# A change to a kernel

A Trainium2 kernel in Tile for eight cores. Each change is traced through the code before it is run; then its result is given, and at the end why.

## The inputs

From the reference program:

~~~python
D_MODEL = 1024
BATCH = 1
SEQ = 512
DEPTH = 2
D_MIX = D_MODEL
CHUNK = 128
A_GROUPS = 4
A_WIDTH = D_MIX // 4
A_HEAD = A_WIDTH // A_GROUPS
B_GROUPS = 4
B_WIDTH = D_MIX // 4
CONV_W = 3
C_HEADS = 4
C_WIDTH = D_MIX // 2
C_HEAD = C_WIDTH // C_HEADS
ROPE_BASE = 10000.0
D_PROJ = 2 * A_WIDTH + 3 * B_WIDTH + 4 * C_WIDTH
D_FF = 2816
MACARON = 0.5
EPS = 1e-6
kernel_name = "hybrid_gmlp_shortconv_retention_macaron"
_drawn_inputs = setup_float32
def setup_float32(seed: int = 0) -> dict:
    key = jax.random.key(0)
    ks = jax.random.split(key, 18)
    f32 = jnp.float32
    def w(k, shape, fan_in):
        return jax.random.normal(k, shape, f32) * (fan_in ** -0.5)
    def gain(k, shape):
        return 1.0 + 0.1 * jax.random.normal(k, shape, f32)
    return {
        "x": jax.random.normal(ks[0], (BATCH, SEQ, D_MODEL), f32),
        "ffn1_norm": gain(ks[1], (DEPTH, D_MODEL)),
        "ffn1_w_gate": w(ks[2], (DEPTH, D_MODEL, D_FF), D_MODEL),
        "ffn1_w_up": w(ks[3], (DEPTH, D_MODEL, D_FF), D_MODEL),
        "ffn1_w_down": w(ks[4], (DEPTH, D_FF, D_MODEL), D_FF),
        "mix_norm": gain(ks[5], (DEPTH, D_MODEL)),
        "w_in": w(ks[6], (DEPTH, D_MODEL, D_PROJ), D_MODEL),
        "gmlp_v_norm": gain(ks[7], (DEPTH, A_WIDTH)),
        "gmlp_w_s": w(ks[8], (DEPTH, A_GROUPS, CHUNK, CHUNK), CHUNK),
        "gmlp_b_s": 1.0 + 0.1 * jax.random.normal(ks[9], (DEPTH, A_GROUPS, CHUNK), f32),
        "conv_w": w(ks[10], (DEPTH, CONV_W, B_WIDTH), CONV_W),
        "ret_gn": gain(ks[11], (DEPTH, C_WIDTH)),
        "w_out": w(ks[12], (DEPTH, D_MIX, D_MODEL), D_MIX),
        "ffn2_norm": gain(ks[13], (DEPTH, D_MODEL)),
        "ffn2_w_gate": w(ks[14], (DEPTH, D_MODEL, D_FF), D_MODEL),
        "ffn2_w_up": w(ks[15], (DEPTH, D_MODEL, D_FF), D_MODEL),
        "ffn2_w_down": w(ks[16], (DEPTH, D_FF, D_MODEL), D_FF),
        "final_norm": gain(ks[17], (D_MODEL,)),
    }
def setup_float32(seed=0):
    import zlib
    import numpy as np
    out = dict(_drawn_inputs(seed))
    spreads = {}
    factors = {}
    for name, (base, spread) in spreads.items():
        noise = np.random.default_rng([zlib.crc32(name.encode()), seed]).standard_normal(out[name].shape)
        drawn = base * np.exp(spread * noise) if base else spread * noise
        out[name] = __import__('jax').numpy.asarray(drawn.astype(out[name].dtype))
    for name, factor in factors.items():
        out[name] = (out[name] * factor).astype(out[name].dtype)
    return out
def setup_inputs():
    return {k: jnp.asarray(v).astype(jnp.bfloat16) for k, v in setup_float32(0).items()}
~~~

## The kernel

This version passes the check below. Parts that the changes do not touch are left out, as marked.

~~~python
import contextlib
import math
import ml_dtypes
import numpy as np
import concourse.bass as bass
from concourse import mybir
BF = mybir.dt.bfloat16
F32 = mybir.dt.float32
ALU = mybir.AluOpType
ACT = mybir.ActivationFunctionType
SYNC = mybir.DependencyInfo(mybir.DependencyClass.Sync, mybir.DependencyReason.DATA)
NCORE = 8
S, D, FF = 512, 1024, 2816
FL = FF // NCORE
DEPTH = 2
NCH = 4
KT = D // 128
EPS = 1e-6
# ... lines 19 to 29 left out
def _consts():
    ident = np.eye(128, dtype=np.float64)
# ... lines 32 to 54 left out
    one = np.ones((128, 1))
    first = np.concatenate([ident, sel, 0.5 * sel, one], axis=1)
# ... lines 57 to 62 left out
def _const_f32():
# ... lines 64 to 66 left out
    neghalf = np.full((128, 1), -0.5)
# ... lines 68 to 101 left out
RAW = (0, 1, 2, 4, 5)
SPLIT = (0, 1, 2, 3)
# ... lines 104 to 111 left out
class Bank:
    def __init__(self, cls, shape, dtype):
        self.cls, self.shape, self.dtype = cls, shape, dtype
        self.left, self.t, self.idx, self.end, self.used = 0, None, None, 0.0, {}
# ... lines 116 to 118 left out
class Sched:
    def __init__(self):
        self.nodes = []
        self.ctx = ("init", 0)
    def add(self, eng, dur, deps, fn=None, banks=(), chain=True, tmin=0.0, stage=None, kind=None):
        n = Node()
        n.kind = kind or eng
        n.ctx = self.ctx
        n.eng, n.dur, n.fn, n.banks, n.chain, n.tmin, n.stage = eng, dur, fn, banks, chain, tmin, stage
        n.deps = [d for d in deps if d is not None]
        n.succ, n.end, n.start, n.idx = [], None, None, len(self.nodes)
        for d in n.deps:
            d.succ.append(n)
        for b in banks:
            b.left += 1
        self.nodes.append(n)
        return n
    def run(self, classes, alloc):
# ... lines 137 to 163 left out
        while left:
# ... lines 165 to 191 left out
            if pick is None:
# ... lines 193 to 196 left out
                for n in order:
                    if n.start is None and any(b.idx is not None for b in n.banks):
                        print("READY held", n.fn.__qualname__, n.stage, [(d.fn.__qualname__ if d.fn else None, d.start) for d in n.deps])
            assert pick is not None, "schedule deadlock"
            t, n = pick
            if n.eng == "PE" and self.fill_after.end is not None:
                f = max(free_t.get("PE", 0.0), self.fill_after.end + 1.0)
# ... lines 204 to 219 left out
            if n.fn is not None:
# ... lines 221 to 223 left out
                print("NODE", eng_map[n.eng], round(n.start, 3), round(n.end, 3), n.fn.__qualname__.split(">.")[-2][:-2] if False else n.fn.__qualname__.replace("kernel.<locals>.", ""), q0, q1, n.stage)
# ... lines 225 to 229 left out
                if not s.pending:
                    ready.setdefault(s.eng, []).append(s)
            left -= 1
        return max(n.end for n in order)
def kernel(tc, ins, outs):
    nc = tc.nc
# ... lines 236 to 242 stand in the diff
    ca_d = nc.inline_tensor(ca_np, name="const_a")
    cb_d = nc.inline_tensor(cb_np, name="const_b")
    cc_d = nc.inline_tensor(cc_np, name="const_core")
    with contextlib.ExitStack() as es:
        cst = es.enter_context(tc.sbuf_pool(name="cst", bufs=1))
        wts = es.enter_context(tc.sbuf_pool(name="wts", bufs=1))
        wff = es.enter_context(tc.sbuf_pool(name="wff", bufs=3))
        xch = es.enter_context(tc.sbuf_pool(name="xch", bufs=1))
        xrp = es.enter_context(tc.sbuf_pool(name="xrp", bufs=2))
        act = es.enter_context(tc.sbuf_pool(name="act", bufs=1))
        CLASSES = {"mm": 3, "dn": 2, "sm": 3}
# ... lines 254 to 258 left out
        es.enter_context(tc.manual_schedule(engines={EN.PE, EN.Activation, EN.DVE, EN.Pool, EN.SP}))
        sc = Sched()
        sc.rank = main_rank
        add = sc.add
        ca = cst.tile([128, ca_np.shape[1]], BF, name="ca")
        cb = cst.tile([128, cb_np.shape[1]], BF, name="cb")
        neghalf_t = cst.tile([128, 1], F32, name="neghalf")
        cc = cst.tile([128, 132], F32, name="cc")
        ident = ca[:, 0:128]
        sel1 = ca[:, 128:144]
        selh = ca[:, 144:160]
        ones_b = ca[:, 160:161]
        shift = [cb[:, 0:128], cb[:, 128:256], ident]
        halo = [cb[:, 256:384], cb[:, 384:512]]
        csn = cb[:, 512:1024].rearrange("p (c n f) -> p c n f", c=2, n=NCH)
        neghalf = neghalf_t[:]
        decay = cc[:, 0:128]
# ... lines 276 to 282 stand in the diff
        win = [wts.tile([128, KT, PW], BF, name=f"win{l}") for l in range(DEPTH)]
        wout = [wts.tile([128, D], BF, name=f"wout{l}") for l in range(DEPTH)]
        wsn = [cst.tile([128, 128], BF, name=f"wsn{l}") for l in range(DEPTH)]
        wsT = [cst.tile([128, 128], BF, name=f"wsT{l}") for l in range(DEPTH)]
        bsc = [cst.tile([128, 1], BF, name=f"bsc{l}") for l in range(DEPTH)]
        bsh = [cst.tile([128, 1], F32, name=f"bsh{l}") for l in range(DEPTH)]
        vgB = [cst.tile([128, 32], BF, name=f"vgB{l}") for l in range(DEPTH)]
        cwB = [cst.tile([128, 3, 32], BF, name=f"cwB{l}") for l in range(DEPTH)]
        gnc = [cst.tile([128, 1], BF, name=f"gnc{l}") for l in range(DEPTH)]
# ... lines 292 to 300 stand in the diff
            def fn():
                d = (nc.sync if eng == SP else nc.scalar).dma_start(out=o_() if callable(o_) else o_, in_=i_)
                if paced and last_mm[0] is not None:
                    tc.add_manual_dep(d.ins, last_mm[0].ins.name, SYNC, reason="pace")
            s = add(eng, 0.4 if eng == SP else 0.1, list(deps) + all_loads[-8:-7], fn, tmin=tmin)
            all_loads.append(add(DMA, kb / 331.0, [s], kind="LP" if paced else "LD"))
            return all_loads[-1]
        ld = {}
        W = {}
        def ffn_loads(l, f, after=None, tmin=0.0, gap=0.0, mid=None):
            key = (l, f)
            def get(i):
                def g():
                    if key not in W:
                        W[key] = (
                            wff.tile([128, KT, 2, FL], BF, name="wgu"),
                            wff.tile([128, 3, D], BF, name="wd"),
                        )
                    return W[key][i]
                return g
            paced = tmin > 0.0
            out = []
            t = [tmin]
            def one(o_, i_, kb):
                out.append(load(o_, i_, kb, after or (), t[0], paced))
                t[0] += gap
            step = 2 if paced else 4
            for k in range(0, KT, step):
                for i, nm in enumerate(("gate", "up")):
                    src = ins[f"{f}_w_{nm}"][l].rearrange("(k p) f -> p k f", p=128)
                    one((lambda i=i, k=k: get(0)()[:, k:k + step, i, :]), src[:, k:k + step, :], 90 * step)
            if mid:
                mid()
            src = ins[f"{f}_w_down"][l]
            one(lambda: get(1)()[:, 0, :], src[0:128, :], 262)
            one(lambda: get(1)()[:, 1, :], src[128:256, :], 262)
# ... lines 337 to 350 stand in the diff
        def mix_win_load(l, deps=(), tmin=0.0, paced=False):
            def get():
                if wraw[l] is None:
                    wraw[l] = wts.tile([128, 3328], BF, name="wraw")
                return wraw[l]
            out = []
            npc = 2
            w_ = 3328 // npc
            for j in range(npc):
                out.append(load((lambda j=j: get()[:, j * w_:(j + 1) * w_]),
                                ins["w_in"][l, :, j * w_:(j + 1) * w_], 852 / npc, deps, tmin + j * 1.5, paced))
            ld["win", l] = out
        def mix_small_loads(l, tmin=0.0, paced=False):
            out = []
            def one(o_, i_, kb):
                out.append(load(o_, i_, kb, (), tmin, paced))
            one(wsn[l][:], ins["gmlp_w_s"][l, bass.ds(hd, 1)].rearrange("o t s -> (o t) s"), 64)
            one(bsc[l][:], ins["gmlp_b_s"][l, bass.ds(hd, 1)].rearrange("o (t u) -> (o t) u", u=1), 16)
            one(vgB[l][:], ins["gmlp_v_norm"][l:l + 1, bass.ds(pid * 32, 32)].to_broadcast([128, 32]), 32)
            one(gnc[l][64:128, :], ins["ret_gn"][l, bass.ds(pid * 64, 64)].rearrange("(p u) -> p u", u=1), 16)
            one(cwB[l][:], ins["conv_w"][l:l + 1, :, bass.ds(pid * 32, 32)].to_broadcast([128, 3, 32]), 96)
            one(wout[l][0:32, :], ins["w_out"][l, bass.ds(pid * 32, 32), :], 64)
            one(wout[l][32:64, :], ins["w_out"][l, bass.ds(pid * 32 + 256, 32), :], 64)
            one(wout[l][64:128, :], ins["w_out"][l, bass.ds(pid * 64 + 512, 64), :], 128)
            ld["small", l] = out
        coll = [None]
        sem_i = [0]
        def exchange(out_ap, in_ap, **kw):
            s_ = coll[0].sems[sem_i[0]]
            sem_i[0] += 1
            inc = coll[0].remote_dma_broadcast_einops(out_ap, in_ap, remote_sem=s_, **kw)
            coll[0].wait_inc(s_, inc, acquire=[out_ap])
        def add_exchange(deps, fn, kb=262):
            tr = add(POOL, 0.12, deps, fn)
            return add(DMA, 0.73 * kb / 262, [tr])
        def mix_win_stage(l, eng):
            def parts():
# ... lines 388 to 414 left out
            for i, sz in enumerate(sizes):
                ne = nc.vector if eng == DVE else nc.gpsimd
                dur = 0.07 + sz / 3840.0 if eng == DVE else 0.06 + sz / 1000.0
                def fn(i=i, ne=ne):
                    o_, i_, _ = parts()[i]
                    ne.tensor_copy(o_, i_)
                done.append(add(eng, dur, ld["win", l], fn, chain=False))
            ld["winx", l] = [add_exchange(
                done, (lambda c=c: exchange(win[l][:, :, c:c + 320], wst[l][:, :, c:c + 320],
                                            rearrange="R p S c -> S p R c")), 655) for c in (0, 320)]
        def mix_small_prep(l):
            bk = Bank("sm", [128, 128], BF)
            tmp = cst.tile([128, 128], BF, name=f"wstmp{l}")
            a = add(PE, 0.1, [ld["small", l][0], ld["ca"]],
                    lambda: nc.tensor.transpose(bk.t[:], wsn[l][:], ident), [bk])
            b_ = add(ACTE, 0.16, [a], lambda: nc.scalar.mul(tmp[:], bk.t[:], 0.5), [bk])
            c = add(POOL, 0.3, [b_], lambda: nc.gpsimd.affine_select(
                out=wsT[l][:], in_=tmp[:], pattern=[[1, 128]], compare_op=ALU.is_ge,
                fill=0.0, base=0, channel_multiplier=-1))
            d = add(DVE, 0.07, [ld["small", l][1]],
                    lambda: nc.vector.tensor_scalar(bsh[l][:], bsc[l][:], 0.5, None, ALU.mult))
            e = add(DVE, 0.07, [ld["small", l][3]],
                    lambda: nc.vector.tensor_copy(gnf[l][64:128, :], gnc[l][64:128, :]))
            f = add(DVE, 0.4, [e, ld["small", l][7]], lambda: nc.vector.tensor_scalar(
                wout[l][64:128, :], wout[l][64:128, :], gnf[l][64:128, :], None, ALU.mult))
            ld["prep", l] = [c, d, f] + ld["small", l]
# ... lines 441 to 448 stand in the diff
            def tr():
                for i in range(i0, i1):
                    nc.tensor.transpose(bk.t[:, i - i0, :], g8[:, i, :], ident[0:8, 0:8])
            p_ = add(PE, 0.06 * (i1 - i0), deps + [ld["ca"]], tr, [bk])
            return add(DVE, 0.1, [p_], lambda: nc.vector.tensor_copy(gT[:, i0:i1, :], bk.t[:]), [bk])
        gain0_n = gains(0, 2, [ld["g0"]])
        gainf_n = add(DVE, 0.07, [gain0_n], lambda: nc.vector.tensor_copy(gTf[:], gT[:, 0, :]))
        xready = {}
# ... lines 457 to 463 stand in the diff
            sc.ctx = ("init", n)
            T = {}
            def sq():
                T["junk"] = act.tile([128, D], BF, name="junk", tag=f"ob{n}")
                T["ss"] = tile("ss", [128, 1], F32, n)
                nc.scalar.activation(T["junk"][:], xs[n][:], ACT.Square, accum_out=T["ss"][:])
            a = add(ACTE, 1.04, [ld["x", n]], sq)
            def ms():
                T["ms"] = tile("ms", [128, 1], F32, n)
                nc.vector.tensor_scalar(T["ms"][:], T["ss"][:], 1.0 / D, EPS, ALU.mult, ALU.add)
            b = add(DVE, 0.07, [a], ms)
            def rs():
                rs0[n] = tile("rs", [128, 1], F32, n)
                nc.gpsimd.tensor_tensor(rs0[n][:], T["ms"][:], neghalf, ALU.pow)
            c = add(POOL, 0.51, [b, nh_n], rs)
            rready[0, n] = [c]
            evs = []
            for q in range(4):
                bk = Bank("dn" if n == 0 and q >= 2 else "sm", [128, 2, 128], BF)
                def tr(q=q, bk=bk):
                    for k in range(2):
                        o = (2 * q + k) * 128
                        nc.tensor.transpose(bk.t[:, k, :], xs[n][:, o:o + 128], ident)
                e = add(PE, 0.2, [ld["x", n], ld["ca"]], tr, [bk])
                def ev(q=q, bk=bk):
                    if q < 3:
                        nc.vector.tensor_tensor(
                            xT0[n][:, 2 * q:2 * q + 2, :], bk.t[:],
                            gT[:, 0, 2 * q:2 * q + 2].unsqueeze(2).to_broadcast([128, 2, 128]), ALU.mult)
                    else:
                        for k in range(2):
                            nc.scalar.activation(xT0[n][:, 2 * q + k, :], bk.t[:, k, :], ACT.Copy,
# ... lines 496 to 514 stand in the diff
            last_mm[0] = nc.tensor.matmul(*a, **k)
        def ffn(b, n, l, f):
            T = {}
            stage = ("main", b, n)
            woven = (b, n) == (0, 0)
            bx = Bank("mm", [128, 2, 96], F32)
            bg = Bank("mm", [128, 2, 128], F32)
            bu = Bank("mm", [128, 2, 128], F32)
            first = list(xready[b, n])
            pcs = ld[l, f]["gu"]
            q_ = len(pcs) // 2
            def g_x(k0):
                def fn():
                    w = W[l, f][0]
                    for k in range(k0, k0 + 2):
                        mm(bx.t[:], xT_k(b, n, k), w[:, k, :, 256:352], start=(k == 0), stop=(k == KT - 1))
                return fn
            def g_w(bk, wi, j, k0):
                def fn():
                    w = W[l, f][0]
                    for k in range(k0, k0 + 4):
                        mm(bk.t[:, j, :], w[:, k, wi, j * 128:(j + 1) * 128], xT_k(b, n, k),
                           start=(k == 0 and (j == 0 or not woven)), stop=(k == KT - 1 and (j == 1 or not woven)))
                return fn
            def wblock(bk, wi, prev):
                for j in range(2):
                    for k0 in (0, 4):
                        prev = [add(PE, 0.268, prev + pcs[0:(k0 // 4 + 1) * q_], g_w(bk, wi, j, k0), [bk],
                                    chain=False, stage=stage)]
                return prev
            def xblock(prev):
                for k0 in range(0, KT, 2):
                    prev = [add(PE, 0.2, prev + pcs[0:(k0 // 4 + 1) * q_], g_x(k0), [bx], chain=False, stage=stage)]
                return prev
            if woven:
                halves = {}
                p_ = first
                for h_ in range(2):
# ... lines 553 to 555 left out
                    for wi, bk_ in ((0, bg), (1, bu)):
                        for j in range(2):
                            p_ = [add(PE, 0.268, p_ + pcs[0:(h_ + 1) * q_], g_w(bk_, wi, j, 4 * h_), [bk_],
                                      chain=False, stage=stage)]
# ... lines 560 to 584 left out
            else:
# ... lines 586 to 595 left out
                rB = add(ACTE, 0.16, [rbm], f_rB, [bR])
                def f_gs():
                    T["gs"] = tile("gs", [128, 2, 128], F32, n)
                    nc.vector.tensor_tensor(T["gs"][:], bg.t[:], T["rB"][:].unsqueeze(1).to_broadcast([128, 2, 128]),
                                            ALU.mult)
                gs = add(DVE, 0.335, pg + [rB], f_gs, [bg])
                sg = add(ACTE, 0.31, [gs], silu)
            pu = pu0 if woven else wblock(bu, 1, pg)
            hh = add(DVE, 0.335, pu + [sg], lambda: nc.vector.tensor_tensor(
                get_h()[:, 0:2, :], T["sg"][:], bu.t[:], ALU.mult), [bu])
# ... lines 606 to 608 left out
            d = ld[l, f]["d"]
            partial_out(b, n, (2, 0, 1), lhs, {2: [h2, d[2]], 0: [hh, d[0]], 1: [hh, d[1]]}, False,
                        (lambda: rs_ap(b, n)) if b in RAW else None, rready.get((b, n), []))
        def partial_out(b, n, ks, lhs, kdeps, whole, scale=None, sdeps=()):
# ... lines 613 to 615 left out
            for j in range(2):
                bk = Bank("dn", [128, 512], F32)
                prev = []
                for i, kk in enumerate(ks):
                    def fn(j=j, i=i, kk=kk, bk=bk):
                        a, w = lhs(kk)
                        mm(bk.t[:], a, w[:, j * 512:(j + 1) * 512], start=(i == 0), stop=(i == len(ks) - 1))
                    prev = [add(PE, 0.265, prev + kdeps[kk], fn, [bk])]
                def cp(o, w, e, j=j, bk=bk):
                    def fn():
                        if "ob" not in T:
                            T["ob"] = act.tile([128, D], BF, name=f"ob{n}", tag=f"ob{n}")
                        dst, src = T["ob"][:, j * 512 + o:j * 512 + o + w], bk.t[:, o:o + w]
                        if scale is None:
                            nc.vector.tensor_copy(dst, src) if e == DVE else nc.scalar.copy(dst, src)
                        elif e == DVE:
                            nc.vector.tensor_scalar(dst, src, scale(), None, ALU.mult)
                        else:
# ... lines 634 to 640 stand in the diff
                    xs_.append(add_exchange(cps, lambda j=j: exchange(
                        recv[n][:, j * 512:(j + 1) * 512], T["ob"][:, j * 512:(j + 1) * 512],
                        rearrange="R (S a) f -> S (R a) f"), 131))
                    cps = []
            if not xs_:
                xs_.append(add_exchange(cps, lambda: exchange(recv[n][:], T["ob"][:], rearrange="R (S a) f -> S (R a) f")))
            reduce_norm(b, n, xs_)
        carry = {}
        def mixer(b, n, l):
            T = {}
            stage = ("main", b, n)
            b1 = Bank("mm", [128, 256], F32)
            b2 = Bank("mm", [128, 384], F32)
            first = list(xready[b, n]) + ld["winx", l]
            def group(bk, c0, c1, k0):
                def fn():
                    lh = xTg[n][:].rearrange("p R k r -> p (R k r)").rearrange("p (r k) -> p r k", k=KT)
                    for k in range(k0, k0 + 2):
                        mm(bk.t[:], lh[:, :, k], win[l][:, k, c0:c1], start=(k == 0), stop=(k == KT - 1))
                return fn
            pq = first
            for k0 in range(0, KT, 2):
                pq = [add(PE, 0.265, pq, group(b1, 0, 256, k0), [b1], chain=False, stage=stage)]
            pv = pq
            for k0 in range(0, KT, 2):
                pv = [add(PE, 0.395, pv, group(b2, 256, 640, k0), [b2], chain=False, stage=stage)]
            raw = b in RAW
            rs_ = rsg[b % 2][n][:] if raw else 1.0
            rr = rready.get((b, n), [])
# ... lines 670 to 673 left out
            qk = add(ACTE, 0.265 + ap, pq + rr, f_qk, [b1])
            def f_t12():
                T["t12"] = tile("t12", [128, 2, 4, 64], BF, n)
                nc.vector.tensor_tensor(T["t12"][:], T["qk"][:].unsqueeze(1).to_broadcast([128, 2, 4, 64]),
                                        csn[:, :, n, :].unsqueeze(2).to_broadcast([128, 2, 4, 64]), ALU.mult)
            t12 = add(DVE, 0.337, [qk, ld["cb"]], f_t12)
# ... lines 680 to 686 left out
            def f_vb():
                T["vb"] = tile("vb", [128, 128], BF, n)
                nc.scalar.activation(T["vb"][:], b2.t[:, 0:128], ACT.Copy, scale=rs_)
            vb = add(ACTE, 0.16 + ap, pv + rr, f_vb, [b2])
# ... lines 691 to 693 left out
            sgg = add(ACTE, 0.11 + ap, pv + rr, f_sg, [b2])
            def f_ab():
                T["ab"] = tile("ab", [128, 192], BF, n)
                nc.scalar.activation(T["ab"][:], b2.t[:, 192:384], ACT.Copy, scale=rs_)
            ab = add(ACTE, 0.215 + ap, pv + rr, f_ab, [b2])
            def f_x2():
                T["x2"] = tile("x2", [128, 96], BF, n)
                nc.scalar.activation(T["x2"][:], T["ab"][:, 0:96], ACT.Square, scale=math.sqrt(0.044715))
            x2 = add(ACTE, 0.173, [ab], f_x2)
            bT = Bank("sm", [128, 2, 128], BF)
            def f_tr():
                for q in range(2):
                    nc.tensor.transpose(bT.t[:, q, :], T["rot"][:, q, :, :], ident)
            tr = add(PE, 0.14, [rot], f_tr, [bT])
# ... lines 708 to 710 left out
            qkT = add(ACTE, 0.265, [tr], f_qkT, [bT])
            bS = Bank("sm", [128, 128], F32)
            scr = add(PE, 0.07, [qkT], lambda: nc.tensor.matmul(
                bS.t[:], T["qkT"][:, 1, :], T["qkT"][:, 0, :], start=True, stop=True), [bS])
            def f_scm():
                T["scm"] = tile("scm", [128, 128], BF, n)
                nc.vector.tensor_tensor(T["scm"][:], bS.t[:], decay, ALU.mult)
            scm = add(DVE, 0.2, [scr, ld["cc"]], f_scm, [bS])
            kvn = None
            prev = carry.get((b, n - 1))
            if n < NCH - 1:
# ... lines 722 to 728 stand in the diff
                def f_sf():
                    T["sf"] = tile("sf", [128, 128], BF, n)
                    if n == 0:
                        nc.vector.tensor_copy(T["sf"][:], bK.t[:])
                    else:
                        nc.vector.scalar_tensor_tensor(T["sf"][:], prev["T"]["sf"][:], gamc, bK.t[:], ALU.mult, ALU.add)
                sf = add(DVE, 0.2 if n == 0 else 0.265, [kv, ld["cc"]] + ([prev["sf"]] if n else []), f_sf, [bK])
                kvn = (sf, sf)
            bR = Bank("sm", [128, 128], F32)
            def f_pr():
                nc.tensor.matmul(bR.t[:], T["scm"][:], T["vb"][:], start=True, stop=(n == 0))
                if n > 0:
                    nc.tensor.matmul(bR.t[:], T["qkT"][:, 0, :], prev["T"]["sf"][:], start=False, stop=True)
            pr = add(PE, 0.14, [scm, vb] + ([prev["sb"]] if n else []), f_pr, [bR])
            def f_st():
                T["st"] = tile("st", [128, 6], F32, n)
                nc.vector.bn_stats(T["st"][:], bR.t[:])
            def f_mv():
                T["mv"] = tile("mv", [128, 2], F32, n)
# ... lines 748 to 754 stand in the diff
            def f_yt():
                T["yt"] = tile("yt", [128, 64], F32, n)
                nc.vector.scalar_tensor_tensor(T["yt"][:], bR.t[:, 0:64], T["mv"][:, 0:1], T["sgg"][:],
                                               ALU.subtract, ALU.mult)
            def get_y():
                if "y" not in T:
                    T["y"] = tile("y", [128, 128], BF, n)
                return T["y"]
            def f_yc():
# ... lines 764 to 773 stand in the diff
            def f_t4():
                T["t4"] = tile("t4", [128, 96], BF, n)
                nc.vector.scalar_tensor_tensor(T["t4"][:], T["x2"][:], 1.0, T["ab"][:, 0:96], ALU.add, ALU.mult)
            def f_z3():
                T["z3"] = tile("z3", [128, 3, 32], BF, n)
                nc.gpsimd.tensor_tensor(T["z3"][:], T["z"][:].unsqueeze(1).to_broadcast([128, 3, 32]), cwB[l][:], ALU.mult)
# ... lines 780 to 782 left out
            def f_z2():
                T["z2"] = tile("z2", [128, 96], F32, n)
                nc.vector.scalar_tensor_tensor(T["z2"][:], T["th"][:], 1.0, T["ab"][:, 0:96], ALU.add, ALU.mult)
            def f_st2():
                T["st2"] = tile("st2", [128, 6], F32, n)
                nc.vector.bn_stats(T["st2"][:], T["z2"][:, 32:96])
            def f_mv2():
                T["mv2"] = tile("mv2", [128, 2], F32, n)
# ... lines 791 to 797 stand in the diff
            def f_vn():
                T["vn"] = tile("vn", [128, 32], F32, n)
                nc.vector.scalar_tensor_tensor(T["vn"][:], T["z2"][:, 32:64], T["mv2"][:, 0:1], vgB[l][:],
                                               ALU.subtract, ALU.mult)
# ... lines 802 to 815 stand in the diff
            bA = Bank("sm", [128, 32], F32)
            pa = add(PE, 0.05, [vnb] + ld["prep", l], lambda: nc.tensor.matmul(
                bA.t[:], wsT[l][:], T["vnb"][:], start=True, stop=True), [bA])
            ya = add(DVE, 0.163, [pa, z2], lambda: nc.vector.scalar_tensor_tensor(
                get_y()[:, 0:32], bA.t[:], bsh[l][:], T["z2"][:, 0:32], ALU.add, ALU.mult), [bA])
            bB = Bank("sm", [128, 32], F32)
# ... lines 822 to 827 left out
            cv = add(PE, 0.14, [z3, ld["cb"], ld["ca"]] + ([prev["z3"]] if n else []), f_cv, [bB])
            yb = add(DVE, 0.1, [cv, ab], lambda: nc.vector.tensor_tensor(
                get_y()[:, 32:64], bB.t[:], T["ab"][:, 96:128], ALU.mult), [bB])
# ... lines 831 to 833 left out
            bY = Bank("sm", [128, 128], BF)
            yTt = add(PE, 0.07, [ya, yb, yc], lambda: nc.tensor.transpose(bY.t[:], T["y"][:], ident), [bY])
# ... lines 836 to 838 left out
            yT = add(ACTE, 0.16, [yTt], f_yT, [bY])
            partial_out(b, n, (0,), lambda kk: (T["yT"][:], wout[l][:]), {0: [yT] + ld["prep", l]}, True)
        def reduce_norm(b, n, parts):
            T = {}
            sel = sel1 if b % 3 == 1 else selh
            bA = Bank("sm", [128, 128], F32)
            np_ = KT // len(parts)
# ... lines 846 to 849 left out
            red = [add(PE, 0.185 / len(parts), [p_], (lambda j=j: f_red(j)), [bA]) for j, p_ in enumerate(parts)]
            def f_xr():
                T["xr"] = xrp.tile([128, 128], F32, name=f"xres{n}")
                nc.vector.tensor_tensor(T["xr"][:], bA.t[:], xres[n][:], ALU.add)
                xres[n] = T["xr"]
# ... lines 855 to 857 left out
                T["sq"] = tile("sq", [128, 128], BF, n)
                nc.scalar.activation(T["sq"][:], T["xr"][:], ACT.Square)
            sq = add(ACTE, 0.2, [xr], f_sq)
            last = b == NBLK - 1
            raw = b + 1 in RAW
            def f_xg():
                T["xg"] = act.tile([128, KT, 16], BF if raw or last else F32, name=f"xg{n}", tag=f"xg{n}")
                xo = T["xg"][:]
                if raw:
                    xo = xo.rearrange("p k r -> p (k r)").rearrange("p (r k) -> p k r", k=KT)
# ... lines 868 to 870 left out
            xg = add(DVE if raw or last else POOL, 0.2 if raw or last else 0.36, [xr, gains_n, gain0_n], f_xg)
# ... lines 872 to 882 left out
                    nc.tensor.matmul(bB.t[:], T["sq"][:, k * 16:(k + 1) * 16], ones_b, start=(k == 0), stop=(k == KT - 1))
            if last and n in SPLIT:
                ss = add(PE, 0.2, [sq], f_ssk, [bB])
            else:
                sk = add(DVE, 0.2, [sq], f_sk)
                ss = add(PE, 0.1, [sk], lambda: nc.tensor.matmul(
                    bB.t[:], T["sk"][:], ones_b, start=True, stop=True), [bB])
            def f_ms():
                T["ms"] = tile("ms2", [16, 1], F32, n)
                nc.vector.tensor_scalar(T["ms"][:], bB.t[:], 1.0 / D, EPS, ALU.mult, ALU.add)
            ms = add(DVE, 0.07, [ss], f_ms, [bB])
            def f_rs():
                T["rs"] = tile("rs2f" if raw or last else "rs2", [16, 1], F32 if raw or last else BF, n)
                nc.gpsimd.tensor_tensor(T["rs"][:], T["ms"][:], neghalf[0:16, :], ALU.pow)
            rs = add(POOL, 0.51, [ms], f_rs)
            if raw:
                rready[b + 1, n] = [add_exchange(
                    [rs], lambda: exchange(rsg[(b + 1) % 2][n][:], T["rs"][:], repeat="R a f -> S (R a) f"), 40)]
                return
            if not last:
                bC = Bank("sm", [128, 16], F32)
                bc = add(PE, 0.14, [rs], lambda: nc.tensor.matmul(
                    bC.t[:], T["rs"][:].to_broadcast([16, 128]), ident[0:16, 0:16], start=True, stop=True), [bC])
                def f_xn():
                    T["xn"] = tile("xn", [128, KT, 16], BF, n)
                    xo = T["xn"][:]
                    xo = xo.rearrange("p k r -> p (k r)").rearrange("p (r k) -> p k r", k=KT)
                    nc.vector.tensor_tensor(xo, T["xg"][:], bC.t[:].unsqueeze(1).to_broadcast([128, KT, 16]), ALU.mult)
                xn = add(DVE, 0.2, [bc, xg], f_xn, [bC])
                xready[b + 1, n] = [add_exchange(
                    [xn], lambda: exchange(xTg[n][:], T["xn"][:], repeat="R p k r -> S p R k r"))]
                return
            cps = []
            for q in range(2):
                bk = Bank("sm", [16, 512], BF)
                def f_tr(q=q, bk=bk):
                    for k in range(4):
                        nc.tensor.transpose(bk.t[:, k * 128:(k + 1) * 128], T["xg"][:, 4 * q + k, :], ident)
                def f_cp(q=q, bk=bk):
                    if "fo" not in T:
                        T["fo"] = act.tile([16, D], BF, name="fo", tag=f"ob{n}")
                    dst = T["fo"][:, q * 512:(q + 1) * 512]
                    if q:
                        nc.vector.tensor_scalar(dst, bk.t[:], T["rs"][:], None, ALU.mult)
                    else:
                        nc.scalar.activation(dst, bk.t[:], ACT.Copy, scale=T["rs"][:])
                t_ = add(PE, 0.31, [xg], f_tr, [bk])
# ... lines 930 to 942 stand in the diff
        ld["g"].append(load(g8[:, 6, :], ins["final_norm"].rearrange("(k p) -> k p", p=128), 4))
        mix_win_load(0)
# ... lines 945 to 952 stand in the diff
        mix_win_stage(0, DVE)
        mix_small_prep(0)
        T0, GAP = 21.0, 2.0
        t = ffn_loads(0, "ffn2", tmin=T0, gap=GAP)
        t = ffn_loads(1, "ffn1", tmin=t, gap=GAP)
        mix_win_load(1, tmin=t, paced=True)
        mix_small_loads(1, tmin=t + 5.0, paced=True)
        sc.ctx = ("main", 3, 3)
# ... lines 961 to 964 left out
        for b in range(NBLK):
            l, w = divmod(b, 3)
            if b == NBLK - 1:
                ffn_loads(1, "ffn2", after=main_nodes[0], tmin=t, gap=GAP)
            n0 = len(sc.nodes)
            for n in range(NCH):
                sc.ctx = ("main", b, n)
                if w == 1:
                    mixer(b, n, l)
# ... lines 974 to 980 stand in the diff
        def filler(where, cnt):
            t_ = pools[where].tile([128, 128], F32, name=f"{where[0]}{where[1]}", tag="t")
            for _ in range(cnt):
                nc.tensor.matmul(t_[:], ident, ident, start=True, stop=True)
        sc.filler, sc.fill_after = filler, ld["ca"]
        total = sc.run(CLASSES, alloc)
        print("modelled", total)
~~~

## The check

Each version is built for the chip and then run in the instruction-level simulator with its race detector on. The run must end, and the outputs must be finite and agree with the reference within bounds. A version can fail by a data race, a semaphore race, a deadlock, NaN or inf, wrong values, a read of memory that it has not written, or a refusal by the build. The simulator fills memory that was never written with NaN and refuses most reads of bytes that still belong to an earlier tile. Tile gives a tile its slot at its first write; tiles of one tag take their slots in the order in which the code first writes them, while other ready work may be reordered; a deadlock over slots is found when the kernel is built.

## Change 1, to the kernel above

~~~diff
--- before.py
+++ after.py
@@ -236,7 +236,6 @@
     G = [list(range(NCORE))]
     pid = nc.sync.partition_id()
     hd = nc.sync.snap(pid // 2)
-    pid_v = nc.vector.partition_id()
     PE, ACTE, DVE, POOL, SP, DMA = "PE", "ACT", "DVE", "POOL", "SP", "DMA"
     NBLK = 3 * DEPTH
     ca_np, cb_np, cc_np = _const_a(), _const_b(), _const_core()
@@ -276,7 +275,8 @@
         zeta = cc[:, 128:129]
         epsc = cc[:, 129:130]
         gamc = cc[:, 130:131]
-        xs = [cst.tile([128, D], BF, name=f"xs{n}") for n in range(NCH)]
+        xs = [cst.tile([128, D], BF, name="xs0")]
+        xown = cst.tile([64, D], BF, name="xown")
         gT = cst.tile([128, 7, KT], BF, name="gT")
         gTf = cst.tile([128, KT], F32, name="gTf")
         g8 = cst.tile([8, 7, 128], BF, name="g8")
@@ -292,9 +292,8 @@
         gnf = [cst.tile([128, 1], F32, name=f"gnf{l}") for l in range(DEPTH)]
         recv = [xch.tile([128, D], BF, name=f"recv{n}") for n in range(NCH)]
         xTg = [xch.tile([128, NCORE, KT, 16], BF, name=f"xTg{n}") for n in range(NCH)]
-        xT0 = [xch.tile([128, KT, 128], BF, name=f"xT0{n}") for n in range(NCH)]
+        xT0 = [xch.tile([128, KT, 128], BF, name="xT00")]
         rsg = [[xch.tile([128, 1], F32, name=f"rsg{i}_{n}") for n in range(NCH)] for i in range(2)]
-        selown = cst.tile([128, 16], BF, name="selown")
         last_mm = [None]
         all_loads = []
         def load(o_, i_, kb, deps=(), tmin=0.0, paced=False, eng=SP):
@@ -337,14 +336,15 @@
             one(lambda: get(1)()[0:96, 2, :], src[256:352, :], 197)
             ld[key] = {"gu": out[0:2 * KT // step], "d": out[2 * KT // step:]}
             return t[0]
-        def load_x(n):
-            ld["x", n] = load(xs[n][:], ins["x"][0, n * 128:(n + 1) * 128, :], 262)
         warm = cst.tile([128, 1], F32, name="warm")
         nh_n = add(DVE, 0.07, [], lambda: nc.vector.memset(neghalf, -0.5))
         warm_n = add(ACTE, 1.4, [nh_n], lambda: nc.scalar.activation(warm[:], neghalf, ACT.Silu))
-        load_x(0)
+        ld["x", 0] = load(xs[0][:], ins["x"][0, 0:128, :], 262)
         ld["ca"] = load(ca[:], ca_d[:], 80)
         ld["g0"] = load(g8[:, 0:2, :], ins["ffn1_norm"].rearrange("l (k p) -> k l p", p=128), 8)
+        ld["xown"] = load(xown[:].rearrange("(n r) d -> n r d", r=16),
+                          ins["x"][0].rearrange("(n c r) d -> n c r d", c=NCORE, r=16)[:, bass.ds(pid, 1)].rearrange(
+                              "n o r d -> n (o r) d"), 131)
         GI = [2, 4, 1, 3, 5, 6]
         wraw = [None] * DEPTH
         wst = [None] * DEPTH
@@ -441,8 +441,6 @@
         def tile(nm, shape, dt, n):
             return act.tile(shape, dt, name=f"{nm}{n}")
         sc.ctx = ("init", 60)
-        selown_n = add(DVE, 0.07, [ld["ca"]],
-                       lambda: nc.vector.tensor_copy(selown[:], ca[:, bass.ds(pid_v * 16, 16)]), tmin=7.5)
         sc.ctx = ("init", 0)
         def gains(i0, i1, deps):
             bk = Bank("mm", [128, i1 - i0, KT], BF)
@@ -457,7 +455,7 @@
         rready = {}
         rs0 = [None] * NCH
         def rs_ap(b, n):
-            return rsg[b % 2][n][:] if b else rs0[n][:]
+            return rsg[b % 2][n][:] if b or n else rs0[n][:]
         xres = [None] * NCH
         xres_n = {}
         def init_chunk(n):
@@ -496,19 +494,46 @@
                                                  scale=gTf[:, 2 * q + k:2 * q + k + 1])
                 evs.append(add(DVE if q < 3 else ACTE, 0.34 if q < 3 else 0.5, [e, gain0_n, gainf_n], ev, [bk]))
             xready[0, n] = evs
-            bk2 = Bank("sm", [128, 128], F32)
-            def own():
-                for k in range(KT):
-                    nc.tensor.matmul(bk2.t[:, k * 16:(k + 1) * 16], xs[n][:, k * 128:(k + 1) * 128], selown[:],
-                                     start=True, stop=True)
-            f = add(PE, 0.25, [selown_n, ld["x", n]], own, [bk2], chain=False, stage=("own", n))
-            def cp():
-                t = xrp.tile([128, 128], F32, name=f"xres{n}")
-                nc.vector.tensor_copy(t[:], bk2.t[:])
-                xres[n] = t
-            xres_n[n] = add(DVE, 0.2, [f], cp, [bk2], chain=False, stage=("own", n))
+        def init_own():
+            sc.ctx = ("init", 1)
+            T = {}
+            bk = Bank("dn", [128, KT, 64], BF)
+            def tr(h):
+                for k in range(4 * h, 4 * h + 4):
+                    nc.tensor.transpose(bk.t[:, k, :], xown[:, k * 128:(k + 1) * 128], ident[0:64, 0:64])
+            tr_n = [add(PE, 0.2, [ld["xown"], ld["ca"]], lambda h=h: tr(h), [bk]) for h in range(2)]
+            def sq():
+                T["junk"] = act.tile([64, D], BF, name="junk", tag="ob1")
+                T["ss"] = act.tile([64, 1], F32, name="ssown")
+                nc.scalar.activation(T["junk"][:], xown[:], ACT.Square, accum_out=T["ss"][:])
+            a = add(ACTE, 1.04, [ld["xown"]], sq)
+            def ms():
+                T["ms"] = act.tile([64, 1], F32, name="msown")
+                nc.vector.tensor_scalar(T["ms"][:], T["ss"][:], 1.0 / D, EPS, ALU.mult, ALU.add)
+            b_ = add(DVE, 0.07, [a], ms)
+            def rs():
+                T["rs"] = act.tile([64, 1], F32, name="rsown")
+                nc.gpsimd.tensor_tensor(T["rs"][:], T["ms"][:], neghalf[0:64, :], ALU.pow)
+            c = add(POOL, 0.51, [b_, nh_n], rs)
+            for n in range(NCH):
+                sc.ctx = ("init", 1 + n)
+                def cp(n=n):
+                    xres[n] = xrp.tile([128, 128], F32, name=f"xres{n}")
+                    nc.vector.tensor_copy(xres[n][:].rearrange("p (k r) -> p k r", r=16), bk.t[:, :, n * 16:(n + 1) * 16])
+                def xg(n=n):
+                    T["xg", n] = act.tile([128, KT, 16], BF, name=f"xg{n}", tag=f"xg{n}")
+                    xo = T["xg", n][:].rearrange("p k r -> p (k r)").rearrange("p (r k) -> p k r", k=KT)
+                    nc.vector.tensor_tensor(xo, bk.t[:, :, n * 16:(n + 1) * 16],
+                                            gT[:, 0, :].unsqueeze(2).to_broadcast([128, KT, 16]), ALU.mult)
+                if n:
+                    g = add(DVE, 0.2, tr_n + [gain0_n], xg, [bk])
+                    xready[0, n] = [add_exchange(
+                        [g], lambda n=n: exchange(xTg[n][:], T["xg", n][:], repeat="R p k r -> S p R k r"))]
+                    rready[0, n] = [add_exchange(
+                        [c], lambda n=n: exchange(rsg[0][n][:], T["rs"][n * 16:(n + 1) * 16, :], repeat="R a f -> S (R a) f"), 40)]
+                xres_n[n] = add(DVE, 0.2, tr_n, cp, [bk], chain=False, stage=("own", n))
         def xT_k(b, n, k):
-            if b == 0:
+            if b == 0 and n == 0:
                 return xT0[n][:, k, :]
             return xTg[n][:].rearrange("p R k r -> p (R k r)").rearrange("p (r k) -> p r k", k=KT)[:, :, k]
         def mm(*a, **k):
@@ -634,7 +659,7 @@
                             nc.scalar.activation(dst, src, ACT.Copy, scale=scale())
                     return fn
                 prev = prev + list(sdeps)
-                e = DVE if j == 0 else ACTE
+                e = DVE if j == 0 and not whole else ACTE
                 dur = (0.6 if e == DVE else 0.48) if scale is None else (0.66 if e == DVE else 0.57)
                 cps.append(add(e, dur, prev, cp(0, 512, e), [bk]))
                 if b == NBLK - 1 and n in SPLIT:
@@ -722,7 +747,7 @@
                 def f_vz():
                     T["vz"] = tile("vz", [128, 128], BF, n)
                     nc.vector.tensor_scalar(T["vz"][:], T["vb"][:], zeta, None, ALU.mult)
-                vz = add(DVE, 0.11, [vb, ld["cc"]], f_vz)
+                vz = add(DVE, 0.165, [vb, ld["cc"]], f_vz)
                 bK = Bank("sm", [128, 128], F32)
                 kv = add(PE, 0.07, [rot, vz], lambda: nc.tensor.matmul(
                     bK.t[:], T["rot"][:, 1, :, :], T["vz"][:], start=True, stop=True), [bK])
@@ -748,7 +773,7 @@
                 nc.vector.bn_aggr(T["mv"][:], T["st"][:])
             def f_ve():
                 T["ve"] = tile("ve", [128, 1], F32, n)
-                nc.vector.tensor_scalar(T["ve"][:], T["mv"][:, 1:2], epsc, None, ALU.add)
+                nc.gpsimd.tensor_tensor(T["ve"][:], T["mv"][:, 1:2], epsc, ALU.add)
             def f_rc():
                 T["rc"] = tile("rc", [128, 1], F32, n)
                 nc.gpsimd.tensor_tensor(T["rc"][:], T["ve"][:], neghalf, ALU.pow)
@@ -764,10 +789,10 @@
                 nc.vector.tensor_scalar(get_y()[:, 64:128], T["yt"][:], T["rc"][:], None, ALU.mult)
             st = add(DVE, 0.2, [pr], f_st, [bR])
             mv = add(DVE, 0.08, [st], f_mv)
-            ve = add(DVE, 0.13, [mv, ld["cc"]], f_ve)
+            ve = add(POOL, 0.142, [mv, ld["cc"]], f_ve)
             rc = add(POOL, 0.51, [ve], f_rc)
             yt = add(DVE, 0.2, [mv, sgg], f_yt, [bR])
-            yc = add(DVE, 0.105, [yt, rc], f_yc)
+            yc = add(DVE, 0.165, [yt, rc], f_yc)
             def f_z():
                 T["z"] = tile("z", [128, 32], BF, n)
                 nc.gpsimd.tensor_tensor(T["z"][:], T["ab"][:, 128:160], T["ab"][:, 160:192], ALU.mult)
@@ -791,7 +816,7 @@
                 nc.vector.bn_aggr(T["mv2"][:], T["st2"][:])
             def f_ve2():
                 T["ve2"] = tile("ve2", [128, 1], F32, n)
-                nc.vector.tensor_scalar(T["ve2"][:], T["mv2"][:, 1:2], 4.0 * EPS, None, ALU.add)
+                nc.gpsimd.tensor_tensor(T["ve2"][:], T["mv2"][:, 1:2], cc[:, 131:132], ALU.add)
             def f_ra():
                 T["ra"] = tile("ra", [128, 1], F32, n)
                 nc.gpsimd.tensor_tensor(T["ra"][:], T["ve2"][:], neghalf, ALU.pow)
@@ -802,14 +827,14 @@
             def f_vnb():
                 T["vnb"] = tile("vnb", [128, 32], BF, n)
                 nc.scalar.activation(T["vnb"][:], T["vn"][:], ACT.Copy, scale=T["ra"][:])
-            z = add(POOL, 0.16, [ab], f_z)
+            z = add(POOL, 0.2, [ab], f_z)
             t4 = add(DVE, 0.17, [x2, ab], f_t4)
             z3 = add(POOL, 0.323, [z] + ld["prep", l], f_z3)
             th = add(ACTE, 0.175, [t4], f_th)
             z2 = add(DVE, 0.17, [th], f_z2)
             st2 = add(DVE, 0.135, [z2], f_st2)
             mv2 = add(DVE, 0.08, [st2], f_mv2)
-            ve2 = add(DVE, 0.07, [mv2], f_ve2)
+            ve2 = add(POOL, 0.142, [mv2, ld["cc"]], f_ve2)
             ra = add(POOL, 0.51, [ve2], f_ra)
             vn = add(DVE, 0.165, [mv2] + ld["prep", l], f_vn)
             vnb = add(ACTE, 0.213, [vn, ra], f_vnb)
@@ -930,13 +955,13 @@
                 cps.append(add(DVE if q else ACTE, 0.39 if q else 0.57, [t_, rs], f_cp, [bk]))
             fin = xTg[n][:].rearrange("p R k r -> p (R k r)")
             w = D // len(parts)
-            for j in range(len(parts)):
+            for j in reversed(range(len(parts))):
                 src = cps[j:j + 1] if len(parts) == 2 else cps
                 g = add_exchange(src, lambda j=j: exchange(
                     fin[:, j * w:(j + 1) * w], T["fo"][:, j * w:(j + 1) * w], repeat="R a f -> S (R a) f"), 262 / len(parts))
                 add(SP, 0.4, [g], lambda j=j: nc.sync.dma_start(
                     out=outs[0][0, n * 128:(n + 1) * 128, j * w:(j + 1) * w], in_=fin[:, j * w:(j + 1) * w]))
-        ffn_loads(0, "ffn1", mid=lambda: [load_x(n) for n in range(1, NCH)])
+        ffn_loads(0, "ffn1")
         ld["g"] = []
         for i, nm in ((2, "mix_norm"), (4, "ffn2_norm")):
             ld["g"].append(load(g8[:, i:i + 2, :], ins[nm].rearrange("l (k p) -> k l p", p=128), 8))
@@ -945,8 +970,8 @@
         ld["cb"] = load(cb[:], cb_d[:], 262)
         ld["cc"] = load(cc[:], cc_d[bass.ds(pid, 1)].rearrange("o p f -> (o p) f"), 70)
         mix_small_loads(0)
-        for n in range(NCH):
-            init_chunk(n)
+        init_chunk(0)
+        init_own()
         sc.ctx = ("init", 50)
         gains_n = gains(2, 7, ld["g"])
         sc.ctx = ("main", 0, 3)
@@ -974,7 +999,7 @@
                 else:
                     ffn(b, n, l, "ffn1" if w == 0 else "ffn2")
             main_nodes[b] = [q for q in sc.nodes[n0:] if q.eng == PE and q.banks[0].cls in ("mm", "dn")]
-        NS = 2 * NCH * NBLK + NCH * (len(RAW) - 1) + 2 * DEPTH + 2 * len(SPLIT)
+        NS = 2 * (NCH - 1) + 2 * NCH * NBLK + NCH * (len(RAW) - 1) + 2 * DEPTH + 2 * len(SPLIT)
         coll[0] = es.enter_context(
             tc.collective(replica_groups=G, shared_outs=[t_[:] for t_ in recv + xTg + win + rsg[0] + rsg[1]], sems=NS))
         sc.nc = nc
~~~

### Trace

1. Hunks in order.
- `pid_v` and `selown` go.
- `xs` and `xT0` shrink to one entry; `xown` [64, 1024] BF is new.
- `load_x` goes; `xs[0]` and `xown` are loaded directly.
- `rs_ap` takes `rs0` only for b = 0, n = 0.
- The own-column matmuls leave `init_chunk`. `init_own` adds one "dn" bank, tags `ob1`, `xg1..3`, `ssown`, `msown`, `rsown`, and six exchanges into `xTg[1..3]` and `rsg[0][1..3]`.
- `xT_k` uses `xT0` only for b = 0, n = 0.
- Whole outputs copy on ACT.
- `f_ve` and `f_ve2` move to Pool; the second reads `cc[:, 131:132]`. Modelled durations change.
- The final exchanges run in reverse j.
- `NS` grows.

2. Do removed names have readers left? `selown` was read only by `own()`, which is removed with it. `xs[n]` and `xT0[n]` are indexed inside `init_chunk`, now called only with 0, and in `xT_k` only at n = 0. `ffn_loads(0, "ffn1")` leaves `mid=None`, so `if mid:` skips. `rs0[0]` is still written by `rs`, and `rs_ap(0, 0)` is the only printed read.

3. Which rows reach `xown`? The source is `"(n c r) d -> n c r d"` with c = 8, r = 16, sliced at c = pid, then `"n o r d -> n (o r) d"`: shape [4, 16, 1024]. Element (n, r) is token n·128 + pid·16 + r. The destination view `"(n r) d -> n r d"` also has shape [4, 16, 1024]; (0,0) is row 0, (0,15) row 15, (1,0) row 16, (3,15) row 63. By flat indexing every one of the 64 rows is written once.

4. Is that destination legal for a DMA? Its dims step 16 rows, 1 row, 1 element, so dim 1 steps partitions. The Trainium skill's DMA page warns that on the SBUF side the partition comes from dim 0 only and that a later dim stepping whole partitions builds, runs and mis-addresses. Carried literally, row (0,1) would land past the tile's row in partition 0, and partitions 1 to 15 would stay unwritten. Against that, 16 groups of one row inside a step of 16 rows is exactly one run of 64 partitions with a step of one row, which can be written as [row, 64], [1, 1024]. The page's own example, `(k p) f -> p k f`, cannot be folded that way. No printed line shows the fold. This remains open, and is the largest risk.

5. Transposes in `init_own`: input [64, 128], `ident[0:64, 0:64]`, output `bk.t[:, k, :]` [128, 64] BF. The bank holds 8·64·2 = 1024 bytes, under 2 KiB. Each output starts at a multiple of 128 bytes with an even count, so the paired 2-byte writes land aligned. These 2-byte transposes do not accumulate, so clearing bits in this bank harms nothing.

6. `cp(n)` reads columns n·16 to n·16+15 for all k and writes `xres[n]` as p, k, r: position k·16 + r, as the removed matmuls wrote `k * 16:(k + 1) * 16`. For n = 0 it uses columns 0–15, for n = 3 columns 48–63. The core's tokens match. All cps depend on both `tr_n`, so the eight transposes precede the read. `xrp` gives each `xres{n}` its own name with two buffers, so the residual update can take a second one.

7. Layout of the new `xTg` contents. `xg(n)` writes through `"p (r k) -> p k r"`, so position r·8 + k. The exchange puts the 128 elements in block R; `xT_k` flattens to R·128 + r·8 + k and reads it as `"(r k)"`, giving row R·16 + r at k. For n = 1, R = 2, r = 3, this is token 128 + 35. The gain is applied once, by `gT[:, 0, :]`, written by `gains(0, 2)` on which `g` depends through `gain0_n`. The product has one PSUM input.

8. The scale: `ss`, `ms`, `rs` run on 64 partitions; `neghalf[0:64, :]` starts at the same partition. Slice n·16 to n·16+15 goes to `rsg[0][n]`, 16 rows from each of eight cores: 128. `partial_out` receives `rready.get((b, n), [])`, so the scale read waits. The left-out lines that form `rbm` are unseen.

9. Can a later remote write overwrite `xTg[1]` while it is read? The b = 0 reduction sends into `xTg[n]` only after `recv[n]` has arrived from every core. A core sends its `ob` only after its down matmuls, which need `hh` and `h2`, which need all matmuls that read `xTg[n]`. The same chain covers `rsg[0][n]`: both copies that read the scale precede the one exchange. The next write of `rsg[0]` is for b = 2, later still.

10. Semaphores. Before: outputs 24 + 4 for the split last block, xready 20, rready 16, window 4, final 8, total 76; the formula gives 48 + 16 + 4 + 8 = 76. Six more is `2 * (NCH - 1)`, giving 82. Each exchange takes a fresh `sems[sem_i[0]]`, so no two share one.

11. Slots and banks. `ob1` junk is written by `sq` in init, and has no reader; the later `ob1` tile follows it. `xg1..3` init tiles are read by their exchange, and the b = 0 `xg` follows after reduction, which depends on that exchange through the matmuls. The own bank needs `cp` for n = 0..3 and three `xg`; all wait only on `tr_n` and gains, none on a later "dn" user. No cycle appears in the printed dependencies. SBUF loses three `xs` and three `xT0`, and gains one `xown` of equal row size plus a few words.

12. Pool operands. `f_ve` takes SBUF F32 `T["mv"]` and `epsc`; `f_ve2` takes `cc[:, 131:132]`. Both nodes depend on `ld["cc"]`, and the tile is 132 wide, so column 131 is loaded. Its value is in left-out lines; it should be 4·EPS, and nothing printed confirms it. The neighbour `f_ra` uses the same partitions, hence the same Q7 cores, and Tile makes the wait. `f_ve` on Pool touches no PSUM.

13. Whole copies: `nc.scalar.copy` from an F32 bank to BF SBUF is legal, and `cps` still gathers both halves. In the final loop, j = 1 waits on `cps[1]`, which wrote columns 512–1023; j = 0 on `cps[0]`. Each slice and its store agree.

14. Weighing: layout, counts, slots and cross-core ordering close on printed lines. The riskiest new access is the `xown` load; `"(n r) d -> n r d"` names 64 consecutive rows once each, which favours correct data by flat indexing, though the page's warning about partition steps is not fully closed. Column 131 is second. The forecast is a pass; if it fails, misplaced or unwritten `xown` rows would be met first.

Verdict before the run: it passes the check (chance of passing: 66 in 100).

### Result

The version read memory that it had not written, or went out of bounds.

~~~text
concourse.bass_interp.WorkerFailure: Worker process crashed during simulation: 1 (exit code 1), 2 (exit code 1), 3 (exit code 1), 4 (exit code 1), 5 (exit code 1), 6 (exit code 1), 7 (exit code 1), 8 (exit code 1)
Worker 1 raised ValueError: xown_145: access pattern [[16384, 4], [1, 16384]] at element offset 0, with 2-byte elements, spans bytes [0, 32768) of each partition, counted from the tensor's first byte there, but the tensor's bytes there are [0, 2048). On trn2 a run past the end does not wrap into the next partition: it lands on whatever is allocated after the tensor in the same one. Keep the access inside the tensor, or allocate one tensor that covers the whole range
(The other workers' errors are in this exception's `raised`, and on stderr.)
~~~

## Trying a fix

Step 4 of the trace already found this fault, though step 14 weighed it as likely harmless. Its 64-partition fold does not happen: the message's [[16384, 4], [1, 16384]] keeps four partitions, and `xown` rows of 16 · 1024 elements span 32768 bytes against 2048.

~~~diff
--- before.py
+++ after.py
@@ -343,7 +343,6 @@
         ld["ca"] = load(ca[:], ca_d[:], 80)
         ld["g0"] = load(g8[:, 0:2, :], ins["ffn1_norm"].rearrange("l (k p) -> k l p", p=128), 8)
-        ld["xown"] = load(xown[:].rearrange("(n r) d -> n r d", r=16),
-                          ins["x"][0].rearrange("(n c r) d -> n c r d", c=NCORE, r=16)[:, bass.ds(pid, 1)].rearrange(
-                              "n o r d -> n (o r) d"), 131)
+        ld["xown"] = [load(xown[n * 16:(n + 1) * 16, :],
+                           ins["x"][0, bass.ds(pid * 16 + n * 128, 16), :], 33) for n in range(NCH)]
         GI = [2, 4, 1, 3, 5, 6]
         wraw = [None] * DEPTH
@@ -502,10 +501,10 @@
                 for k in range(4 * h, 4 * h + 4):
                     nc.tensor.transpose(bk.t[:, k, :], xown[:, k * 128:(k + 1) * 128], ident[0:64, 0:64])
-            tr_n = [add(PE, 0.2, [ld["xown"], ld["ca"]], lambda h=h: tr(h), [bk]) for h in range(2)]
+            tr_n = [add(PE, 0.2, ld["xown"] + [ld["ca"]], lambda h=h: tr(h), [bk]) for h in range(2)]
             def sq():
                 T["junk"] = act.tile([64, D], BF, name="junk", tag="ob1")
                 T["ss"] = act.tile([64, 1], F32, name="ssown")
                 nc.scalar.activation(T["junk"][:], xown[:], ACT.Square, accum_out=T["ss"][:])
-            a = add(ACTE, 1.04, [ld["xown"]], sq)
+            a = add(ACTE, 1.04, ld["xown"], sq)
             def ms():
                 T["ms"] = act.tile([64, 1], F32, name="msown")
~~~

Each of the four loads fills 16 partitions with one 1024-element row apiece, so dim 0 alone steps partitions and no access leaves the 2048 bytes. The rows are tokens n·128 + pid·16 + r, and both users wait for all four. No tile or collective semaphore is added. The remaining risks are column 131 of `cc`, unprinted, and a fault in the six new exchanges that the crash hid; both look smaller, so a pass is favoured. Chance of passing: 77 in 100.

The patched version passed the check.

The pass confirms that the four loads stay inside `xown` and that the tokens, column 131 of `cc` and the six new exchanges agree with the reference within bounds; the patched version was not run on a chip. The patch cures the fault and keeps the change. It gives up the single load: three more entries in `all_loads` change which load `all_loads[-8:-7]` names for the next few loads.

## Why change 1 failed

The rule decides the case, and it comes from the Trainium skill's DMA page: on the SBUF side the partition comes from dim 0 only, and later steps run on inside that partition. Before the change there was no `xown`; `xs[n][:]` was loaded with its 128 partitions in dim 0.

The load would go wrong on a chip too. The skill records that such a DMA builds, runs and mis-addresses (measured on trn2). Here partitions 0, 16, 32 and 48 would each receive 16 rows, 15 of them over neighbouring bytes, and the other 60 partitions of `xown` would stay unwritten (not run).

The trace in hindsight. Step 4 held the rule and let it go. It worked out that row (0,1) "would land past the tile's row in partition 0", then offered that the dims are "exactly one run of 64 partitions" and left the point open. That fold was assumed. The dims that merge, as the message's [1, 16384] shows, are the inner two: dim 1 steps 1024 and dim 2 covers 1024. Multiplying out steps and counts of `"(n r) d -> n r d"` shows the overrun before any run.

Step 3 closed its check "by flat indexing", which is the very reading that the rule denies for SBUF. Step 4 named partitions 1 to 15 as unwritten, which describes the first group alone; the other three groups leave 15 each as well. Step 14 then wrote that the view "favours correct data by flat indexing", over a measured rule that nothing printed had answered, though it did name misplaced or unwritten `xown` rows as the first suspect.

The counts in step 10 hold, 76 before and 82 after. Column 131, which step 12 left to unprinted lines, gave no trouble when the patched version ran.

To carry over. When a change rearranges the SBUF side of a DMA, write out [step, count] per dim and check that every dim after the first stays inside one partition's row. A split of the partition axis such as `"(n r) d -> n r d"` calls for separate DMAs, or for the blocking to be done on the DRAM side. A destination walked through a DGE shape register is exempt.
